# A change to a kernel

A Trainium2 kernel in raw Bass. Each change is traced through the code before it is run; then its result is given, and at the end why.

## The inputs

From the reference program:

~~~python
D_MODEL = 1024
BATCH = 1
SEQ = 512
DEPTH = 1
DEC_BATCH = 1
DEC_SEQ = 32
PAST_LEN = 512
CHUNK = 64
N_HEADS = 16
Q_LORA = 256
KV_LORA = 128
NOPE_DIM = 64
ROPE_DIM = 32
V_DIM = 64
QK_DIM = NOPE_DIM + ROPE_DIM
ROPE_THETA = 10000.0
Q_BLOCK = 128
LRU_WIDTH = D_MODEL
LRU_BLOCKS = 8
LRU_BLOCK_W = LRU_WIDTH // LRU_BLOCKS
LRU_CONV_W = 4
RG_C = 8.0
D_FF = 2816
FFN_CONV_W = 3
EPS = 1e-6
N_IN = Q_LORA + KV_LORA + ROPE_DIM + LRU_WIDTH + 2 * D_MODEL
IN_SPLITS = (Q_LORA,
             Q_LORA + KV_LORA,
             Q_LORA + KV_LORA + ROPE_DIM,
             Q_LORA + KV_LORA + ROPE_DIM + LRU_WIDTH,
             Q_LORA + KV_LORA + ROPE_DIM + LRU_WIDTH + D_MODEL)
kernel_name = 'hybrid_mla_rglru_convffn_stream_step'
~~~

The reference program's inputs, by name, type and shape:

~~~text
x_prompt: float32 [1, 512, 1024]
x_sample: float32 [1, 32, 1024]
cache_kv_latent: float32 [1, 1, 512, 128]
cache_k_rope: float32 [1, 1, 512, 32]
state_lru_h: float32 [1, 1, 1024]
state_lru_conv: float32 [1, 1, 3, 1024]
state_ffn_conv: float32 [1, 1, 2, 5632]
g_mix_norm: float32 [1, 1024]
w_in: float32 [1, 1024, 3488]
g_q_a: float32 [1, 256]
w_q_b: float32 [1, 256, 1536]
g_kv_a: float32 [1, 128]
w_kv_b: float32 [1, 128, 2048]
g_qn: float32 [1, 64]
g_qr: float32 [1, 32]
g_kn: float32 [1, 64]
g_kr: float32 [1, 32]
lru_conv_w: float32 [1, 4, 1024]
lru_conv_b: float32 [1, 1024]
w_rg: float32 [1, 8, 128, 128]
b_rg: float32 [1, 1024]
w_ig: float32 [1, 8, 128, 128]
b_ig: float32 [1, 1024]
lru_lambda: float32 [1, 1024]
w_out: float32 [1, 1024, 1024]
g_ffn_norm: float32 [1, 1024]
w_up: float32 [1, 1024, 5632]
ffn_conv_w: float32 [1, 3, 5632]
ffn_conv_b: float32 [1, 5632]
w_down: float32 [1, 2816, 1024]
~~~

## The kernel

This version passes the check below. Parts that the changes do not touch are left out, as marked.

~~~python
import numpy as np
import concourse.bass as bass
from concourse import mybir
from concourse.alu_op_type import AluOpType as ALU
F32 = mybir.dt.float32
F32R = mybir.dt.float32r
I32 = mybir.dt.int32
ACT = mybir.ActivationFunctionType
X = mybir.AxisListType.X
P = 128
D = 1024
KD = D // P
SEQ, DEC, PAST = 512, 32, 512
CHUNK = 64
NH, NOPE, ROPE, VD = 16, 64, 32, 64
# ... lines 16 to 20 left out
KF = FF // P
LAT = QL + KVL + ROPE
EPS = 1e-6
# ... lines 24 to 34 stand in the diff
NT = SEQ // P
TOK = [(i * P, 0, P) for i in range(NT)] + [(S0, LASTP, DEC)]
NTT = len(TOK)
V_GMIX, V_CW, V_CB, V_BR, V_BI, V_LAM, V_H0, V_CS, V_GFF, V_GQA = 0, 8, 40, 48, 56, 64, 72, 80, 104, 112
V_N = V_GQA + NQ
F_W, F_B, F_S = V_N, V_N + 3 * 44, V_N + 4 * 44
NU = 2 * KF
V_ALL = V_N + 6 * NU
FIRST = [("A", 0), ("B", 0)] + [("U", n) for n in range(KD)] + [("A", 1), ("B", 1)]
NF = len(FIRST)
COLUMNS = {"U": LAT, "A": LAT + D, "B": LAT + 2 * D}
I_LAT, I_IN = 0, 4
I_G = I_IN + NF
# ... lines 48 to 62 left out
class Count:
    def __init__(self, sem):
        self.sem, self.n, self.term = sem, 0, 0
    def on(self, instruction, by=1):
        instruction.then_inc(self.sem, by)
        self.n += by
        return self.value()
# ... lines 70 to 85 left out
def layer(nc, i, c, o):
    from contextlib import ExitStack
    ctx = ExitStack()
    with ctx:
        base = 16512
        def at(name, shape, offset, dtype=F32):
            return nc.alloc_sbuf_tensor_at(name, shape, dtype, offset=base + offset)
        XB = KD * T * 4
        place = 0
        def fixed(name, shape, dtype=F32):
            nonlocal place
            n = int(np.prod(shape[1:])) * 4
            t = at(name, shape, place, dtype)
            place += -(-n // 32) * 32
            return t
# ... lines 101 to 106 left out
        vec = fixed("vec", [P, V_ALL])
# ... lines 108 to 110 left out
        xT = fixed("xT", [P, KD, T])
        rsT = fixed("rsT", [P, T])
        raw = fixed("w_raw", [P, 4, KD * P])
# ... lines 114 to 120 stand in the diff
        kt_at = place
        KT = fixed("KT", [P, 4, NK])
        qt_at = place
        QT = fixed("QT", [P, 4, T])
        xs = place
        xnh = fixed("xnh", [P, KD, T], F32R)
        xnl = fixed("xnl", [P, KD, T], F32R)
        sums = fixed("sums", [P, T])
        zone = place
        Kn, Qn, kq_at = [], [], []
        for s in range(2):
            kq_at.append(place)
# ... lines 133 to 139 left out
        rot = at("rot", [P, 2, NTT, 2, ROPE], lru_at)
        v_at = place
        V = fixed("V", [P, 2, NKT, 3, VD])
        p_at = place
        Pn = fixed("Pn", [P, 3, SEQ])
# ... lines 145 to 162 stand in the diff
        vrows = at("vrows", [P, 4, P], region + D * 4)
        dgx = at("dgx", [P, NTT, P], region + D * 4 + 4 * P * 4)
        nat = at("nat", [P, NTT, LAT], qt_at)
        past = at("past", [P, PAST // P, KVL + ROPE], kt_at + 3 * NK * 4)
        krot = at("krot", [P, 4, NTT, HR], kt_at + 2 * NK * 4)
        lsq = at("lsq", [P, NTT, KVL + ROPE], zone + NTT * QL * 4)
        mxh = at("mxh", [P, KD, T], xs, F32R)
        mxl = at("mxl", [P, KD, T], xs + XB, F32R)
        out_hi = [at("out_hi2", [P, KD * P], lru_at, F32R), at("out_hi3", [P, KD * P], v_at, F32R)]
        out_lo = [at("out_lo2", [P, KD * P], kq_at[1], F32R), at("out_lo3", [P, KD * P], wq_at, F32R)]
        assert lru_at + KD * P * 4 <= v_at and v_at + KD * P * 4 <= v1_at and kq_at[1] + KD * P * 4 <= wq_at
        assert wq_at + KD * P * 4 <= lru_at
        place = region
# ... lines 176 to 185 stand in the diff
        sq2 = at("sq2", [P, 2, T], zone)
        nrm = at("nrm", [P, 2, T], zone + 2 * T * 4)
        x2ss = at("x2ss", [P, T], zone + 6 * T * 4)
        assert zone + 7 * T * 4 <= region + 2 * XB + 2 * KF * T * 4
        place = max(att_end, ffn_end)
# ... lines 191 to 193 left out
        yT = at("yT", [P, 2, T], region + 2 * 5 * P * 4)
        assert base + place <= 229368, base + place
        PS = ctx.enter_context(nc.psum_tensor("PS", [P, 8, 512], F32))
        def th(n):
            return ths[n % 6][:, :]
        def uc(n):
            return ucs[n % 6][:, :]
        def gate(kind, m):
            return gates[:, m % 3, "AB".index(kind), :]
        def values_bank(h):
# ... lines 204 to 211 stand in the diff
            return ap.rearrange("p (a b) -> p a b", a=2)
        def score_bank(p, n):
            return PS[:, 2 + 2 * ((p + n) % 2), :]
# ... lines 215 to 220 left out
        s_lw = [sem(f"lruw{s}_in") for s in range(4)]
# ... lines 222 to 226 left out
        s_free = sem("product_evacuated")
# ... lines 228 to 237 left out
        s_tap, s_uc, s_spe, s_sp = sem("conv_first_tap"), sem("conv_ready"), sem("exp_minus_lambda"), sem("softplus_ready")
# ... lines 239 to 241 left out
        s_tail, s_cut, s_h0 = sem("conv_tail_kept"), sem("sample_decay_cleared"), sem("sample_state_set")
# ... lines 243 to 255 left out
        s_hb, s_mix, s_mh, s_ml = sem("gated_recurrence"), sem("mixed"), sem("mixed_hi"), sem("mixed_lo")
        s_x2q, s_ss2, s_x2t = sem("x2_squares"), sem("x2_squares_added"), sem("x2_sums")
        s_x2z = sem("x2_sums_cleared")
        s_gc, s_sg, s_h2, s_hh, s_hl = sem("gate_conv"), sem("gate_silu"), sem("hidden"), sem("hidden_hi"), sem("hidden_lo")
# ... lines 260 to 274 left out
        def one(t, n, *rest):
            return t[(slice(None), bass.ds(n, 1)) + rest] if not isinstance(n, int) else t[(slice(None), slice(n, n + 1)) + rest]
        @block.sync
        def _(sp):
# ... lines 279 to 301 left out
            def w_in_item(t):
                kind, n = FIRST[t - I_IN] if t < I_G else gate_of(t)
# ... lines 304 to 367 left out
            with sp.Fori(0, 2) as it:
                for r in range(12):
                    m, k0 = r // 3, KD * (r % 3)
# ... lines 371 to 384 left out
        def _(pool):
            step = Count(s_pool)
# ... lines 387 to 402 left out
            def store_latents():
# ... lines 404 to 410 left out
                nc.gpsimd.tensor_tensor(k2, krot[:, 2, :, :], krot[:, 3, :, :], ALU.add).then_inc(s_krr, 1)
# ... lines 412 to 416 left out
            def scale_rotation():
# ... lines 418 to 423 left out
                pool.wait_ge(s_pool, step.value())
            def sample_fold():
                pool.wait_ge(s_nn, NTT)
                nc.gpsimd.tensor_tensor(fold, ident[:, 0:R2], ident[:, R2:], ALU.add).then_inc(s_fold, 1)
            def rotate(q):
# ... lines 429 to 431 left out
                for n in range(2):
                    by = rope[:, :, n, :].unsqueeze(2).to_broadcast([P, NTT, 2, ROPE])
                    step.on(nc.gpsimd.tensor_tensor(rot[:, n, :, :, :], qr, by, ALU.mult))
                pool.wait_ge(s_pool, step.value())
# ... lines 436 to 442 stand in the diff
                pool.wait_ge(s_pool, step.value())
                pool.wait_ge(s_hb, p + 1)
                nc.gpsimd.tensor_tensor(h_p, h_p, o_p, ALU.add).then_inc(s_mix, 1)
# ... lines 446 to 458 stand in the diff
                lru_weights(n + 4)
            conv_tail(4)
# ... lines 461 to 479 left out
            pool.wait_ge(s_ml, KD)
            nc.gpsimd.memset(x2ss[:, :], 0.0).then_inc(s_x2z, 1)
            pool.wait_ge(s_x2z, 1)
            for m in range(KD):
# ... lines 484 to 486 left out
                nc.gpsimd.tensor_tensor(x2ss[:, :], x2ss[:, :], sq2[:, m % 2, :], ALU.add).then_inc(s_ss2, 1)
            with pool.Fori(0, NU // 4) as it:
# ... lines 489 to 499 stand in the diff
            pool.dma_start(o[9][0].rearrange("a (m p) -> (a m) p", p=P), stT[8:16, :]).then_inc(s_out, 16)
            pool.dma_start(o[5][0, 0].rearrange("j (m p) -> (j m) p", p=P), stT[16:40, :]).then_inc(s_out, 16)
# ... lines 502 to 506 left out
            for m in range(KD - 2):
                pool.wait_ge(s_yn, 2 * m + 2)
                pool.dma_start(y_p[:, :, m * P:(m + 1) * P], ynat[:, m % 2, 0:NT, :]).then_inc(s_yout[m % 2], 16)
                pool.dma_start(o[1][0][:, m * P:(m + 1) * P], ynat[0:DEC, m % 2, NT, :]).then_inc(s_yout[m % 2], 16)
# ... lines 511 to 514 left out
        def _(act):
            step = Count(s_act)
            def link(ins):
                act.wait_ge(s_act, step.on(ins))
            def split_hi(t, slot, loaded, n=KD * P):
                act.wait_ge(s_w[slot % 4], loaded)
                if not isinstance(t, int) or t >= 2:
                    act.wait_ge(s_used, t - 1)
                nc.scalar.activation(hi[:, slot % 2, 0:n], raw[:, slot % 4, 0:n], ACT.Copy).then_inc(s_hi, 1)
# ... lines 524 to 556 left out
            nc.scalar.activation(vec[:, 8:V_ALL], PS[:, 2, 8:V_ALL], ACT.Copy).then_inc(s_vec, 1)
            act.wait_ge(s_vec, 2)
            nc.scalar.activation(la_s[:, :], vec[:, V_LAM:V_LAM + KD], ACT.Exp, scale=-1.0).then_inc(s_spe, 1)
# ... lines 560 to 562 left out
            for t in range(NTT):
# ... lines 564 to 568 left out
                nc.scalar.activation(junk2[:, t, :], PS[:, 3 + t, 0:QL], ACT.Square, scale=small[:, 3, t:t + 1],
                                     accum_out=small[:, 0, t:t + 1]).then_inc(s_nat, 1)
            split_hi(I_IN + 1, I_IN + 1, 32)
            def first_tap(g, n):
                u_n = U[:, n, :]
# ... lines 574 to 591 stand in the diff
                    act.wait_ge(s_sp, 1)
                if n >= 6:
                    act.wait_ge(s_bt, n - 5)
                nc.scalar.activation(th(n), u_n, ACT.Tanh, scale=la_s[:, n:n + 1]).then_inc(s_lrut, 1)
            def lru_square(n, value):
# ... lines 597 to 601 left out
                nc.scalar.activation(a2[:, n % 3, :], U[:, n, LEAD:], ACT.Square).then_inc(s_a2, 1)
# ... lines 603 to 610 left out
            def latent_columns(t):
# ... lines 612 to 614 left out
                for a in range(NQ):
                    nc.scalar.activation(cqT[:, a, c0:c0 + n], bank[:, a * P:a * P + n], ACT.Copy, scale=vec[:, V_GQA + a:V_GQA + a + 1])
                nc.scalar.activation(latT[:, c0:c0 + n], bank[:, 2 * P:2 * P + n], ACT.Copy)
                nc.scalar.activation(KT[NOPE:QK, 0, c0:c0 + n], bank[NOPE:QK, 3 * P:3 * P + n], ACT.Copy).then_inc(s_lta, 1)
# ... lines 619 to 625 stand in the diff
                    act.wait_ge(s_m2, n + 1)
                    nc.scalar.activation(th(n), th(n), ACT.Sqrt, scale=-1.0).then_inc(s_mult, 1)
            def gate_tanh(g_n):
                nc.scalar.activation(g_n, g_n, ACT.Tanh, scale=0.5).then_inc(s_gt, 1)
# ... lines 630 to 633 left out
            def evacuate_kq(q, u, bank):
# ... lines 635 to 638 left out
                if u < 3:
                    dst = Kn[q % 2][:, 4 * u:4 * u + tiles, :, :].rearrange("p t h n -> p (t h n)")
                    nc.scalar.activation(dst, PS[:, bank, 0:tiles * P], ACT.Copy).then_inc(s_kqf, 1)
                else:
                    t0 = 2 * (u - 3)
                    dst = Qn[q % 2][:, t0:t0 + tiles, :, :].rearrange("p t h n -> p (t h n)")
                    nc.scalar.activation(dst, PS[:, bank, 0:tiles * 2 * QK], ACT.Copy).then_inc(s_kqf, 1)
# ... lines 646 to 659 left out
            def evacuate_v(q, u, bank):
# ... lines 661 to 664 left out
                dst = V[p0:, q % 2, 4 * u:4 * u + tiles, 0:3:2, :]
# ... lines 666 to 677 left out
            def exps(p, n):
# ... lines 679 to 682 left out
                if n < 8:
                    w = width(n)
                    nc.scalar.activation(Pn[:, n % 3, 0:w], bank[:, 0:w], ACT.Exp, bias=sm[:, 2:3]).then_inc(s_e, 1)
                else:
                    nc.scalar.activation(Pn[:, 2, 0:HP], bank[:, 0:HP], ACT.Exp, bias=sm[:, 2:3])
                    nc.scalar.activation(Pn[0:R2, 2, HP:HP + DEC], bank[0:R2, HP:HP + DEC], ACT.Exp, bias=sm[0:R2, 2:3]).then_inc(s_e, 1)
            def probs_columns(p, n):
# ... lines 690 to 696 left out
                nc.scalar.activation(PT[:, b, 0:w], PS[:, 6 + b, 0:w], ACT.Copy).then_inc(s_ptf, 1)
            def head_sums(p, h):
# ... lines 699 to 701 left out
                nc.scalar.activation(sums[rows(h), 0:SEQ], values_bank(h)[rows(1 - h), :], ACT.Copy).then_inc(s_sum, 1)
            def sample_parts(p):
                b = p % 2
                act.wait_ge(s_pv, 9 * p + 9)
                nc.scalar.activation(PT[:, b, SP0:SP0 + P], PS[:, 6 + b, SP0:SP0 + P], ACT.Copy).then_inc(s_es, 1)
            def mixed_hi(m):
# ... lines 708 to 714 stand in the diff
                if q == 1 and v == 0:
                    act.wait_ge(s_bt, 6)
                if v < 2:
                    last = nc.scalar.activation(KT[0:NOPE, 2 * par + 1, v * 512:(v + 1) * 512], bank[NOPE:, :], ACT.Copy,
                                                scale=gkn[NOPE:, :])
# ... lines 720 to 724 left out
            def attend(p):
                kq, following = p + 2 < NP_, p + 1 < NP_
                for n in range(9):
# ... lines 728 to 735 left out
                    if n == 0 and p == 0:
                        squares_queries(1)
                        act.wait_ge(s_free, 11)
# ... lines 739 to 839 left out
            def up_block(it, b):
                for r in range(4):
# ... lines 842 to 845 left out
                    if r % 2 == 1:
                        j = r // 2
                        act.wait_ge(s_gc, it * 4 + (4 * b + r))
                        nc.scalar.activation(uct[:, j, :], uct[:, j, :], ACT.Silu,
                                             bias=vec[:, bass.ds(it * 2 + (F_B + 2 * b + j), 1)]).then_inc(s_sg, 1)
# ... lines 851 to 871 left out
            for part in range(2):
                act.wait_ge(s_yt, last + 1 + part)
                nc.scalar.activation(ynat[:, s, 2 * part:2 * part + 2, :], PS[:, (6, 0)[part], 0:2 * P].rearrange("p (a b) -> p a b", a=2), ACT.Copy).then_inc(s_yn, 1)
            act.wait_ge(s_ysample, 1)
            act.dma_start(o[1][0][:, last * P:(last + 1) * P], ynat[0:DEC, s, NT, :]).then_inc(s_ylast, 16)
        @block.vector
        def _(dve):
            step = Count(s_dve)
            tt, ts, stt = nc.vector.tensor_tensor, nc.vector.tensor_scalar, nc.vector.scalar_tensor_tensor
            def link(ins):
                dve.wait_ge(s_dve, step.on(ins))
            def split_lo(t, slot, n=KD * P):
                dve.wait_ge(s_hi, t + 1)
                tt(lo[:, slot % 2, 0:n], raw[:, slot % 4, 0:n], hi[:, slot % 2, 0:n].bitcast(F32), ALU.subtract).then_inc(s_lo, 1)
            def output_split_lo(r):
                dve.wait_ge(s_hi, I_OUT + r + 1)
                tt(out_lo[r - 2][:, :], raw[:, (I_OUT + r) % 4, :], out_hi[r - 2][:, :].bitcast(F32), ALU.subtract).then_inc(s_lo, 1)
            def newton(y, v, t):
                link(stt(t, y, -0.5, y, ALU.mult, ALU.mult))
                link(tt(t, t, v, ALU.mult))
                link(stt(y, t, 1.5, y, ALU.add, ALU.mult))
            def rsqrt(y, v, t):
# ... lines 894 to 905 stand in the diff
                nc.vector.tensor_copy(xT[:, 4:8, c0:c0 + n], PS[:, 2 * (t % 2) + 1, :].rearrange("p (k n) -> p k n", k=4)[:, :, 0:n]).then_inc(s_xTv, 1)
            def x_lo(high, low, k, g0, count):
                dve.wait_ge(s_xh, count + k + 1)
                stt(low[:, k, :], xT[:, k, :], vec[:, g0 + k:g0 + k + 1], high[:, k, :].bitcast(F32), ALU.mult, ALU.subtract).then_inc(s_xl, 1)
# ... lines 910 to 923 left out
            nc.vector.tensor_copy(rsT[:, S0:], PS[:, 1, 0:DEC]).then_inc(s_rs, 1)
# ... lines 925 to 934 left out
            link(ts(acc, q2, 1.0 / 19, 1.0 / 17, ALU.mult, ALU.add))
            for d in (15, 13, 11, 9, 7, 5, 3, 1):
                link(tt(acc, acc, q2, ALU.mult))
                link(ts(acc, acc, 1.0 / d, None, ALU.add))
            link(tt(acc, acc, q, ALU.mult))
            link(ts(mxl_, lam, -1.0, 0.0, ALU.mult, ALU.max))
            link(stt(acc, acc, 2.0, mxl_, ALU.mult, ALU.add))
            ts(la_s[:, :], acc, -8.0, None, ALU.mult).then_inc(s_sp, 1)
            nc.vector.memset(U[:, :, 0:LEAD], 0.0).then_inc(s_dve, 1)
            step.n += 1
            def latent_norms():
                dve.wait_ge(s_const, 16 * 8)
                ts(bc[:, KVL + NOPE:KVL + QK], bc[:, KVL + NOPE:KVL + QK], SCALE, None, ALU.mult).then_inc(s_gqr, 1)
                link(stt(gkn[:, :], gkn[:, :], SCALE, gqn[:, :], ALU.mult, ALU.mult))
# ... lines 949 to 952 left out
            def latent_tile(t):
                rs = [small[:, 1, a * NTT + t:a * NTT + t + 1] for a in range(3)]
                ts(nat[:, t, 0:QL], nat[:, t, 0:QL], rs[0], None, ALU.mult)
                stt(nat[:, t, QL:QL + KVL], nat[:, t, QL:QL + KVL], rs[1], bc[:, 0:KVL], ALU.mult, ALU.mult)
                stt(nat[:, t, QL + KVL:], nat[:, t, QL + KVL:], rs[2], bc[:, KVL + QK:], ALU.mult, ALU.mult).then_inc(s_nn, 1)
            def conv(n):
                u_n, c_n = U[:, n, :], uc(n)
# ... lines 960 to 967 stand in the diff
            def recurrence(n):
                a_n = U[:, n, LEAD:]
                dve.wait_ge(s_h0, n + 1)
                nc.vector.tensor_tensor_scan(a_n, a_n, uc(n), 0.0, ALU.mult, ALU.add).then_inc(s_rec, 1)
            def lru_input(n):
                dve.wait_ge(s_mult, n + 1)
                dve.wait_ge(s_iu, n + 1)
                tt(uc(n), th(n), uc(n), ALU.mult).then_inc(s_bt, 1)
            def gated_input(n):
                dve.wait_ge(s_lrui, n + 1)
                tt(uc(n), tmps[n % 2][:, :], uc(n), ALU.mult).then_inc(s_iu, 1)
            def past_columns():
                dve.wait_ge(s_lt, 1)
                nc.vector.tensor_copy(latT[:, SEQ:SEQ + PAST], PS[:, 4, :]).then_inc(s_lte, 1)
                dve.wait_ge(s_lt, 2)
                nc.vector.tensor_copy(KT[NOPE:QK, 0, SEQ:SEQ + PAST], PS[NOPE:QK, 5, :]).then_inc(s_lte, 1)
            def latent_columns(t):
# ... lines 985 to 989 left out
                k0 = c0 if t < NT else SEQ + PAST
# ... lines 991 to 1017 left out
            def columns(q, v, bank):
                par, bank = q % 2, PS[:, bank, :]
                dve.wait_ge(s_tr, q * 5 + (v + 1))
                if v < 3:
                    k0, c0, n = (v * 512, 0, 512) if v < 2 else (SEQ + PAST, LASTP, DEC)
# ... lines 1023 to 1044 left out
            def gate_half(item, j):
                kind, m = gate_of(item)
# ... lines 1047 to 1052 left out
                cols = slice(j * HT, (j + 1) * HT)
                tt(gate(kind, m)[:, cols], PS[:, j, 0:HT], rsT[:, cols], ALU.mult).then_inc(s_gf, 1)
            def gated_values(p, h):
                g_p = gate("A", p)[rows(h), 0:SEQ]
                dve.wait_ge(s_gt, gate_count("A", p))
                dve.wait_ge(s_pv, 9 * p + 4 * (h + 1))
                stt(g_p, g_p, 1.0, values_bank(h)[rows(h), :], ALU.add, ALU.mult).then_inc(s_o, 1)
            def gated_sample(p):
                dve.wait_ge(s_sv, p + 1)
                for h in range(2):
                    bank = PS[:, 6 + p % 2, SEQ - R2 + h * DEC:SEQ - R2 + (h + 1) * DEC]
                    g_p = gate("A", p)[rows(h), S0:]
                    stt(g_p, g_p, 1.0, bank[rows(h), :], ALU.add, ALU.mult)
# ... lines 1066 to 1075 stand in the diff
                dve.wait_ge(s_o, 3 * p + 3)
                ins = nc.vector.reciprocal(sums[:, cols], sums[:, cols])
                if j:
# ... lines 1079 to 1085 stand in the diff
                for n in range(9):
                    if n == 6 and following:
                        columns(p + 1, 4, 0)
# ... lines 1089 to 1144 left out
                        mixed_lo(n - 6)
                    if p == 7 and n < 3:
                        mixed_lo(3 + n)
# ... lines 1148 to 1158 stand in the diff
            link(nc.vector.tensor_reduce(small[:, 0, 2 * NTT:3 * NTT], lsq[:, :, KVL:], X, ALU.add))
            split_item(I_IN + 1)
            latent_norms()
            for g in range(9):
                kind, n = FIRST[g]
# ... lines 1164 to 1225 left out
                attend(p)
            gated_sample(7)
            sums_inverse(7, 0)
# ... lines 1229 to 1235 stand in the diff
            tt(h_p, h_p, o_p, ALU.add).then_inc(s_mix, 1)
            mixed_lo(7)
            output_split_lo(3)
            for m in range(KD):
                x_m = xT[:, m, :]
                dve.wait_ge(s_used, I_OUT + m + 1)
                tt(halves(x_m), up_pair(m % 4), halves(x_m), ALU.add).then_inc(s_free, 1)
                dve.wait_ge(s_xh, KD + m + 1)
                stt(x2l[:, m, :], x_m, vec[:, V_GFF + m:V_GFF + m + 1], x2h[:, m, :].bitcast(F32), ALU.mult, ALU.subtract).then_inc(s_xl, 1)
                t = I_OUT + m + (4 if m < 2 else 2)
                if m < 2 or m >= 4:
                    split_lo(t, t)
            nc.vector.memset(upx[:, :, 0:LEAD], 0.0)
            dve.wait_ge(s_x2t, 1)
            ts(halves(nrm[:, 0, :]), PS[:, 4:6, 0:HT], 1.0 / D, EPS, ALU.mult, ALU.add).then_inc(s_ms, 1)
            split_lo(I_UP + 2, 2)
            dve.wait_ge(s_rsg, 1)
            newton(rsT[:, :], nrm[:, 0, :], nrm[:, 1, :])
            def up_block(it, b):
                carried = vec[:, F_S:F_S + 2 * NU].rearrange("p (s m) -> p m s", s=2)
                out_ = st2[:, :, :].rearrange("p (a b) m -> p m a b", a=2)
                for r in range(4):
                    j, is_value = divmod(r, 2)
                    u_r = upx[:, r, :]
# ... lines 1260 to 1282 stand in the diff
            for m in range(KD):
                for q in range(3):
                    t = I_DOWN + 3 * m + q + 2
# ... lines 1286 to 1289 left out
                if m == KD - 1:
                    for j in range(2):
                        dve.wait_ge(s_used, I_DOWN + 3 * (m + 1) + j)
                        cols = slice(j * HT, (j + 1) * HT)
# ... lines 1294 to 1300 stand in the diff
            nc.vector.tensor_copy(ynat[0:DEC, s, NT, :], PS[0:DEC, 1, 0:P]).then_inc(s_ysample, 1)
        @block.tensor
        def _(pe):
            mm = nc.tensor.matmul
            def product(x_h, x_l, rank, items, ready=None, midway=None, at_k=KD - 1):
                total = items[-1][2] + items[-1][3]
                for t, slot, k0, nk in items:
                    pe.wait_ge(s_lo, t + 1)
                    for k in range(nk):
                        if midway is not None and k == at_k:
                            midway()
                        if ready is not None:
                            pe.wait_ge(ready[0], ready[1] + k0 + k + 1)
# ... lines 1314 to 1320 stand in the diff
                _, p0, n = TOK[t]
                pe.wait_ge(s_xt[t], 16)
                if t >= 2:
# ... lines 1324 to 1341 left out
            for t4 in range(4):
                pe.wait_ge(s_lo, t4 + 1)
                for kk, t in [(kk, t) for kk in range(2) for t in range(NTT)] if t4 < 3 else [(kk, t) for t in range(NTT) for kk in range(2)]:
# ... lines 1345 to 1347 left out
                    cols = slice(kk * LAT, (kk + 1) * LAT)
# ... lines 1349 to 1356 left out
                if t4 == 2:
                    pe.wait_ge(s_rsn, 1)
                    for t, (c0, p0, n) in enumerate(TOK):
                        dst = PS[:, 0, c0:c0 + n] if t < NT else PS[:, 1, 0:n]
                        last = mm(dst, ones[:, :], dgx[:, t, p0:p0 + n], start=True, stop=True)
                    last.then_inc(s_rsb, 1)
            def products(it, g0, i0, x_h, x_l):
                for r in range(4):
                    pe.wait_ge(s_free, it * 4 + (g0 + r - 1))
                    product(x_h, x_l, r % 2, [(it * 4 + (i0 + r), r, 0, KD)])
            def lru(n):
                pe.wait_ge(s_lw[n % 4], 32 * (n // 4) + 32)
                pe.wait_ge(s_uc, n + 1)
                if n:
# ... lines 1371 to 1377 stand in the diff
                pe.wait_ge(s_nat, 3)
                for t in range(PAST // P):
                    last = nc.tensor.transpose(PS[:, 4, t * P:(t + 1) * P], past[:, t, 0:P], ident[:, :])
# ... lines 1381 to 1391 left out
            def keys_queries(q, u, bank):
# ... lines 1393 to 1395 left out
                for a in range(TILES[u]):
                    if u < 3:
                        t = 4 * u + a
                        k0 = t * P if t < NKT - 1 else NK - P
# ... lines 1400 to 1425 left out
            def values_in(q, u, bank):
                if u == 0:
                    pe.wait_ge(s_wv[q % 2], 32 * (q // 2) + 32)
                for a in range(TILES[u]):
                    t = 4 * u + a
                    k0 = t * P if t < NKT - 1 else NK - P
                    last = mm(PS[:, bank, a * P:(a + 1) * P], latT[:, k0:k0 + P], wkv[:, q % 2, 1, :], start=True, stop=True)
                last.then_inc(s_v, 1)
            def gate_half(item, j):
                pe.wait_ge(s_lo, item + 1)
                for k in range(KD):
                    cols = slice(k * P, (k + 1) * P)
# ... lines 1438 to 1506 left out
            def output_product(r, k0, nk):
                w_hi, w_lo = (out_hi[r - 2], out_lo[r - 2]) if r in (2, 3) else (hi[:, r % 2, :], lo[:, r % 2, :])
                for k in range(k0, k0 + nk):
                    pe.wait_ge(s_ml, k + 1)
                    cols = slice(k * P, (k + 1) * P)
# ... lines 1512 to 1681 left out
            def y_transpose(m):
# ... lines 1683 to 1688 left out
                for t, (c0, _, n) in enumerate(TOK):
                    dst = PS[0:n, 4 + 2 * s, t * P:(t + 1) * P] if t < NT else PS[0:n, 5 + 2 * s, 0:P]
                    last = nc.tensor.transpose(dst, yT[:, s, c0:c0 + n], ident[:, :])
                last.then_inc(s_yt, 1)
            def last_product(m):
                x_parts = ((hi, hh), (hi, hl), (lo, hh))
                for j, q in ((None, 0), (None, 1), (0, 2), (1, 2)):
                    k0, slot = KD * q, (3 * m + q) % 2
                    pe.wait_ge(s_lo, I_DOWN + 3 * m + q + 1)
                    for k in range(k0, min(k0 + KD, KF)):
                        cols = slice((k - k0) * P, (k - k0 + 1) * P)
# ... lines 1700 to 1706 left out
            def last_y(m):
                s = m % 2
                pe.wait_ge(s_yn, 2 * m - 2)
                for part in range(2):
                    pe.wait_ge(s_free, G_DOWN + m + 1 + part)
                    for t, (c0, _, n) in list(enumerate(TOK))[2 * part:2 + 3 * part]:
                        dst = PS[0:n, (6, 0)[part], t % 2 * P:(t % 2 + 1) * P] if t < NT else PS[0:n, 1, 0:P]
# ... lines 1714 to 1751 left out
def kernel(**inputs):
# ... lines 1753 to 1758 left out
    for name in _INS:
        a = _np.ascontiguousarray(inputs[name])
        arrays[f"in_{name}_dram"] = a
        ins[name] = nc.dram_tensor(f"in_{name}_dram", a.shape, _mybir.dt.from_np(a.dtype), kind="ExternalInput").ap()
# ... lines 1763 to 1770 left out
~~~

## The check

Each version is built for the chip and then run in the instruction-level simulator with its race detector on. The run must end, and the outputs must be finite and agree with the reference within bounds. A version can fail by a data race, a semaphore race, a deadlock, NaN or inf, wrong values, a read of memory that it has not written, or a refusal by the build. The simulator fills memory that was never written with NaN and refuses most reads of bytes that still belong to an earlier tile.

## Change 1, to the kernel above

~~~diff
--- before.py
+++ after.py
@@ -24,11 +24,14 @@
 THETA = 10000.0
 MASKED = -1e30
 SCALE = QK ** -0.5
-PAD = 4
-S0 = SEQ + PAD
+S0 = SEQ
 T = S0 + DEC
 HT = T // 2
+PAD = 4
 LEAD = 4
+US = SEQ + PAD
+TU = US + DEC
+HU = TU // 2
 NK = SEQ + PAST + DEC
 NKT = NK // P + 1
 LASTP = P - DEC
@@ -114,7 +117,7 @@
         hi = fixed("w_hi", [P, 2, KD * P], F32R)
         lo = fixed("w_lo", [P, 2, KD * P], F32R)
         region = place
-        U = fixed("U", [P, KD, LEAD + T])
+        U = fixed("U", [P, KD, LEAD + TU])
         gates = fixed("gates", [P, 3, 2, T])
         cqT = fixed("cqT", [P, NQ, T])
         latT = fixed("latT", [P, NK])
@@ -145,18 +148,18 @@
         PT = fixed("PT", [P, 2, SEQ])
         rope_in = at("rope_in", [P, NTT, 2, HR], place - NTT * 2 * HR * 4)
         att_end = place
-        TB = -(-T * 4 // 32) * 32
+        TB = -(-TU * 4 // 32) * 32
         v1_at = v_at + NKT * 3 * VD * 4
         uc_at = [v1_at, v1_at + TB, lru_at, p_at, p_at + TB, p_at + 2 * TB]
         th_at = [v1_at + 2 * TB, None, lru_at + TB] + [kt_at + 2 * NK * 4 + n * TB for n in range(3)]
         assert lru_at + 2 * TB <= v_at and 3 * TB <= 2 * NK * 4
         assert v1_at + 3 * TB <= p_at and p_at + 4 * TB <= att_end - NTT * 2 * HR * 4 and v_at + 4 * 2 * P * 4 + TB <= v1_at
-        ucs = [at(f"uc{s}", [P, T], uc_at[s]) for s in range(6)]
-        a2 = at("a2", [P, 4, T], qt_at)
-        ths = [a2[:, 3, :] if th_at[s] is None else at(f"th{s}", [P, T], th_at[s]) for s in range(6)]
+        ucs = [at(f"uc{s}", [P, TU], uc_at[s]) for s in range(6)]
+        a2 = at("a2", [P, 4, TU], qt_at)
+        ths = [a2[:, 3, :] if th_at[s] is None else at(f"th{s}", [P, TU], th_at[s]) for s in range(6)]
         lruw = at("lruw", [P, 4, 2, P], v_at)
-        tmps = [at("tmp0", [P, T], v_at + 4 * 2 * P * 4), at("tmp1", [P, T], p_at + 3 * TB)]
-        assert region + D * 4 + 4 * P * 4 + NTT * P * 4 <= region + KD * (LEAD + T) * 4
+        tmps = [at("tmp0", [P, TU], v_at + 4 * 2 * P * 4), at("tmp1", [P, TU], p_at + 3 * TB)]
+        assert region + D * 4 + 4 * P * 4 + NTT * P * 4 <= region + KD * (LEAD + TU) * 4
         xnat = at("xnat", [P, NTT, D], zone)
         junk = at("junk", [P, D], region)
         junk2 = at("junk2", [P, NTT, QL], zone)
@@ -176,10 +179,11 @@
         x2h = fixed("x2h", [P, KD, T], F32R)
         x2l = fixed("x2l", [P, KD, T], F32R)
         assert region + 2 * XB <= kt_at - NK * 4
+        assert qt_at + 4 * TU * 4 <= zone
         hh = fixed("hh", [P, KF, T], F32R)
         hl = fixed("hl", [P, KF, T], F32R)
-        upx = fixed("upx", [P, 4, LEAD + T])
-        uct = fixed("uct", [P, 4, T])
+        upx = fixed("upx", [P, 4, LEAD + TU])
+        uct = fixed("uct", [P, 4, TU])
         stT = fixed("stT", [P, P])
         st2T = fixed("st2T", [P, 2, P])
         ffn_end = place
@@ -204,8 +208,12 @@
             return PS[:, 3 + 2 * h, :]
         def rows(h):
             return slice(h * VD, (h + 1) * VD)
+        def joined(bank):
+            return PS[:, bank:bank + 2, :].rearrange("p a b -> p (a b)")[:, 512 - HT:512 + HT]
+        def joined_half(bank, j):
+            return PS[:, bank + j, 0:HT] if j else PS[:, bank, 512 - HT:512]
         def pair(g):
-            return PS[:, 2 * (g % 2):2 * (g % 2) + 2, 0:HT]
+            return joined(2 * (g % 2))
         def up_pair(r):
             return PS[:, 2 * r:2 * r + 2, 0:HT]
         def halves(ap):
@@ -436,7 +444,7 @@
                 nc.gpsimd.tensor_tensor(q1, rot[:, 0, :, :, 0:HR], rot[:, 1, :, :, HR:], ALU.subtract)
                 nc.gpsimd.tensor_tensor(q2, rot[:, 1, :, :, 0:HR], rot[:, 0, :, :, HR:], ALU.add).then_inc(s_qr, 1)
             def mix(p):
-                o_p, h_p = gate("A", p), U[:, p, LEAD:]
+                o_p, h_p = gate("A", p), U[:, p, LEAD:LEAD + T]
                 pool.wait_ge(s_o, 3 * p + 3)
                 pool.wait_ge(s_ri, p + 1)
                 step.on(nc.gpsimd.tensor_tensor(o_p, o_p, sums[:, :], ALU.mult))
@@ -446,13 +454,13 @@
             pool.wait_ge(s_lout, 64)
             def conv_tail(n):
                 pool.wait_ge(s_free, n + 3)
-                tail = U[:, n, LEAD + T - 72:].rearrange("p (a b) -> p a b", b=36)[:, :, 33:36]
+                tail = U[:, n, LEAD + TU - 72:].rearrange("p (a b) -> p a b", b=36)[:, :, 33:36]
                 nc.gpsimd.tensor_copy(st[:, 2:8, n].rearrange("p (a b) -> p a b", a=2), tail).then_inc(s_tail, 1)
             def sample_starts(n):
                 pool.wait_ge(s_a2, n + 1)
-                step.on(nc.gpsimd.memset(U[:, n, LEAD + S0 - 1:LEAD + S0], 0.0))
+                step.on(nc.gpsimd.memset(U[:, n, LEAD + US - 1:LEAD + US], 0.0))
                 pool.wait_ge(s_bt, n + 1)
-                nc.gpsimd.tensor_copy(uc(n)[:, S0 - 1:S0], vec[:, V_H0 + n:V_H0 + n + 1]).then_inc(s_h0, 1)
+                nc.gpsimd.tensor_copy(uc(n)[:, US - 1:US], vec[:, V_H0 + n:V_H0 + n + 1]).then_inc(s_h0, 1)
             for n in range(4):
                 conv_tail(n)
                 pool.wait_ge(s_lrui, n + 1)
@@ -489,11 +497,13 @@
                 for j in range(2):
                     pool.wait_ge(s_sg, it * 2 + (j + 1))
                     pool.wait_ge(s_gc, it * 4 + (2 * j + 2))
-                    nc.gpsimd.tensor_tensor(uct[:, 2 + j, :], uct[:, j, :], uct[:, 2 + j, :], ALU.mult).then_inc(s_h2, 1)
+                    h_j = uct[:, 2 + j, 0:T]
+                    nc.gpsimd.tensor_tensor(h_j[:, 0:SEQ], uct[:, j, 0:SEQ], h_j[:, 0:SEQ], ALU.mult)
+                    nc.gpsimd.tensor_tensor(h_j[:, S0:], uct[:, j, US:], uct[:, 2 + j, US:], ALU.mult).then_inc(s_h2, 1)
                     pool.wait_ge(s_h2, it * 2 + (j + 1))
-                    nc.gpsimd.tensor_copy(one(hh, it * 2 + j, slice(None))[:, 0], uct[:, 2 + j, :]).then_inc(s_hh, 1)
+                    nc.gpsimd.tensor_copy(one(hh, it * 2 + j, slice(None))[:, 0], h_j).then_inc(s_hh, 1)
                     pool.wait_ge(s_hh, it * 2 + (j + 1))
-                    nc.gpsimd.tensor_tensor(one(hl, it * 2 + j, slice(None))[:, 0], uct[:, 2 + j, :],
+                    nc.gpsimd.tensor_tensor(one(hl, it * 2 + j, slice(None))[:, 0], h_j,
                                             one(hh, it * 2 + j, slice(None))[:, 0].bitcast(F32), ALU.subtract).then_inc(s_hl, 1)
             pool.wait_ge(s_stc, 1)
             pool.dma_start(o[4][0].rearrange("a (m p) -> (a m) p", p=P), stT[0:8, :]).then_inc(s_out, 16)
@@ -574,18 +584,18 @@
                 act.wait_ge(s_free, g + 1)
                 if n >= 6:
                     act.wait_ge(s_rec, n - 5)
-                link(nc.scalar.activation(u_n[:, LEAD + S0 - 3:LEAD + S0], vec[:, V_CS:V_CS + 24].rearrange("p (j m) -> p m j", j=3)[:, n, :],
+                link(nc.scalar.activation(u_n[:, LEAD + US - 3:LEAD + US], vec[:, V_CS:V_CS + 24].rearrange("p (j m) -> p m j", j=3)[:, n, :],
                                           ACT.Copy))
-                nc.scalar.activation(uc(n), u_n[:, 1:1 + T], ACT.Identity, scale=vec[:, V_CW + n:V_CW + n + 1],
+                nc.scalar.activation(uc(n), u_n[:, 1:1 + TU], ACT.Identity, scale=vec[:, V_CW + n:V_CW + n + 1],
                                      bias=vec[:, V_CB + n:V_CB + n + 1]).then_inc(s_tap, 1)
             def lru_gates(n):
                 u_n = U[:, n, LEAD:]
                 act.wait_ge(s_lru, n + 1)
                 act.wait_ge(s_tail, n + 1)
-                step.on(nc.scalar.activation(halves(u_n), PS[:, 4:6, 0:HT], ACT.Sigmoid, bias=vec[:, V_BR + n:V_BR + n + 1]))
+                step.on(nc.scalar.activation(halves(u_n), PS[:, 4:6, 0:HU], ACT.Sigmoid, bias=vec[:, V_BR + n:V_BR + n + 1]))
                 if n >= 2:
                     act.wait_ge(s_iu, n - 1)
-                nc.scalar.activation(halves(tmps[n % 2][:, :]), PS[:, 6:8, 0:HT], ACT.Sigmoid,
+                nc.scalar.activation(halves(tmps[n % 2][:, :]), PS[:, 6:8, 0:HU], ACT.Sigmoid,
                                      bias=vec[:, V_BI + n:V_BI + n + 1]).then_inc(s_lrui, 1)
                 act.wait_ge(s_act, step.value())
                 if n == 0:
@@ -619,7 +629,7 @@
             def last_states():
                 act.wait_ge(s_rec, KD)
                 blocks = slice(0, KD)
-                ends = U[:, blocks, LEAD + T - 72:].rearrange("p n (a b) -> p n a b", b=36)[:, :, :, 35]
+                ends = U[:, blocks, LEAD + TU - 72:].rearrange("p n (a b) -> p n a b", b=36)[:, :, :, 35]
                 nc.scalar.activation(st[:, 0:2, blocks].rearrange("p a n -> p n a"), ends, ACT.Copy).then_inc(s_ends, 1)
             def lru_mults(first, end):
                 for n in range(first, end):
@@ -708,7 +718,7 @@
                 act.wait_ge(s_mix, m + 1)
                 if m == 0:
                     act.wait_ge(s_used, I_OUT)
-                nc.scalar.activation(mxh[:, m, :], U[:, m, LEAD:], ACT.Copy, scale=0.5).then_inc(s_mh, 1)
+                nc.scalar.activation(mxh[:, m, :], U[:, m, LEAD:LEAD + T], ACT.Copy, scale=0.5).then_inc(s_mh, 1)
             def columns_left(q, v, bank):
                 par, bank = q % 2, PS[:, bank, :]
                 act.wait_ge(s_tr, q * 5 + (v + 1))
@@ -894,12 +904,8 @@
                 link(ts(y.bitcast(I32), v.bitcast(I32), -0.5, float(0x5F3759DF), ALU.mult, ALU.add))
                 for _ in range(3):
                     newton(y, v, t)
-            nc.vector.memset(xT[:, :, SEQ:S0], 0.0)
-            nc.vector.memset(cqT[:, :, SEQ:S0], 0.0)
             nc.vector.memset(ones[:, :], 1.0)
             nc.vector.memset(zero[:, :], 0.0)
-            nc.vector.memset(rsT[:, SEQ:S0], 1.0)
-            nc.vector.memset(sums[:, SEQ:S0], 1.0)
             nc.vector.memset(small[0:LASTP, 2, NT:NTT], 1.0).then_inc(s_cpre, 1)
             for t, (c0, _, n) in enumerate(TOK):
                 dve.wait_ge(s_xTd, t + 1)
@@ -960,8 +966,8 @@
                 w = [vec[:, V_CW + 8 * j + n:V_CW + 8 * j + n + 1] for j in range(4)]
                 dve.wait_ge(s_tap, n + 1)
                 for j in (1, 2):
-                    link(stt(c_n, u_n[:, 1 + j:1 + j + T], w[j], c_n, ALU.mult, ALU.add))
-                stt(c_n, u_n[:, 4:4 + T], w[3], c_n, ALU.mult, ALU.add).then_inc(s_uc, 1)
+                    link(stt(c_n, u_n[:, 1 + j:1 + j + TU], w[j], c_n, ALU.mult, ALU.add))
+                stt(c_n, u_n[:, 4:4 + TU], w[3], c_n, ALU.mult, ALU.add).then_inc(s_uc, 1)
             def lru_m2(n):
                 dve.wait_ge(s_a2, n + 1)
                 stt(th(n), a2[:, n % 3, :], 1.0, th(n), ALU.add, ALU.mult).then_inc(s_m2, 1)
@@ -1066,10 +1072,11 @@
                     last = nc.vector.tensor_copy(sums[rows(h), S0:], bank[rows(1 - h), :])
                 last.then_inc(s_o, 1)
             def gated_recurrence(p):
-                h_p = U[:, p, LEAD:]
+                h_p, g_p = U[:, p, LEAD:], gate("B", p)
                 dve.wait_ge(s_ends, 1)
                 dve.wait_ge(s_gt, gate_count("B", p))
-                stt(h_p, gate("B", p), 1.0, h_p, ALU.add, ALU.mult).then_inc(s_hb, 1)
+                stt(h_p[:, 0:SEQ], g_p[:, 0:SEQ], 1.0, h_p[:, 0:SEQ], ALU.add, ALU.mult)
+                stt(h_p[:, S0:T], g_p[:, S0:], 1.0, h_p[:, US:], ALU.add, ALU.mult).then_inc(s_hb, 1)
             def sums_inverse(p, j):
                 cols = slice(j * HT, (j + 1) * HT)
                 dve.wait_ge(s_sum, 2 * p + 2)
@@ -1079,7 +1086,7 @@
                     ins.then_inc(s_ri, 1)
             def mixed_lo(m):
                 dve.wait_ge(s_mh, m + 1)
-                stt(mxl[:, m, :], U[:, m, LEAD:], 0.5, mxh[:, m, :].bitcast(F32), ALU.mult, ALU.subtract).then_inc(s_ml, 1)
+                stt(mxl[:, m, :], U[:, m, LEAD:LEAD + T], 0.5, mxh[:, m, :].bitcast(F32), ALU.mult, ALU.subtract).then_inc(s_ml, 1)
             def attend(p):
                 kq, following = p + 2 < NP_, p + 1 < NP_
                 gate_items = fills(p)
@@ -1148,11 +1155,16 @@
                     if p == 7 and n == 8:
                         mixed_lo(6)
                 gated_values(p, 1)
+            def evacuate_padded(dst, bank):
+                tt(dst[:, 0:SEQ], joined(bank)[:, 0:SEQ], rsT[:, 0:SEQ], ALU.mult)
+                tt(dst[:, US:TU], joined(bank)[:, S0:], rsT[:, S0:], ALU.mult).then_inc(s_free, 1)
             def evacuate_first(g):
                 kind, n = FIRST[g]
                 dve.wait_ge(s_used, I_IN + g + 1)
-                dst = U[:, n, LEAD:] if kind == "U" else gate(kind, n)
-                tt(halves(dst), pair(g), halves(rsT[:, :]), ALU.mult).then_inc(s_free, 1)
+                if kind == "U":
+                    evacuate_padded(U[:, n, LEAD:], 2 * (g % 2))
+                else:
+                    tt(gate(kind, n), pair(g), rsT[:, :], ALU.mult).then_inc(s_free, 1)
             dve.wait_ge(s_nat, NTT)
             link(tt(lsq[:, :, :], nat[:, :, QL:], nat[:, :, QL:], ALU.mult))
             nc.vector.tensor_reduce(small[:, 0, NTT:2 * NTT], lsq[:, :, 0:KVL], X, ALU.add)
@@ -1229,7 +1241,7 @@
             output_split_lo(2)
             sums_inverse(7, 1)
             dve.wait_ge(s_ri, NP_)
-            o_p, h_p = gate("A", 7), U[:, 7, LEAD:]
+            o_p, h_p = gate("A", 7), U[:, 7, LEAD:LEAD + T]
             dve.wait_ge(s_o, 3 * NP_)
             link(tt(o_p, o_p, sums[:, :], ALU.mult))
             dve.wait_ge(s_hb, NP_)
@@ -1260,23 +1272,23 @@
                     dst = uct[:, 2 * is_value + j, :]
                     m0 = j + KF * is_value
                     dve.wait_ge(s_used, it * 4 + (I_UP + 4 * b + r + 1))
-                    tt(halves(u_r[:, LEAD:]), up_pair(r), halves(rsT[:, :]), ALU.mult).then_inc(s_free, 1)
+                    evacuate_padded(u_r[:, LEAD:], 2 * r)
                     if b or r > 1:
                         split_lo(it * 4 + (I_UP + 4 * b + r + 2), r + 2)
                     elif r == 0:
                         split_lo(I_UP + 3, 3)
                     dve.wait_ge(s_free, it * 4 + (G_UP + 4 * b + r + 1))
-                    link(nc.vector.tensor_copy(u_r[:, LEAD + S0 - 2:LEAD + S0], carried[:, bass.ds(it * 2 + (2 * b + m0), 1), :][:, 0]))
+                    link(nc.vector.tensor_copy(u_r[:, LEAD + US - 2:LEAD + US], carried[:, bass.ds(it * 2 + (2 * b + m0), 1), :][:, 0]))
                     w = [vec[:, bass.ds(it * 2 + (F_W + NU * a + 2 * b + m0), 1)] for a in range(3)]
                     bias = vec[:, bass.ds(it * 2 + (F_B + 2 * b + m0), 1)]
                     if b and r == 0:
                         dve.wait_ge(s_hl, it * 2 + 2)
-                    link(ts(dst, u_r[:, 2:2 + T], w[0], bias if is_value else None, ALU.mult, ALU.add) if is_value
-                         else ts(dst, u_r[:, 2:2 + T], w[0], None, ALU.mult))
-                    link(stt(dst, u_r[:, 3:3 + T], w[1], dst, ALU.mult, ALU.add))
-                    tail = u_r[:, LEAD + T - 72:].rearrange("p (a b) -> p a b", b=36)[:, :, 34:36]
+                    link(ts(dst, u_r[:, 2:2 + TU], w[0], bias if is_value else None, ALU.mult, ALU.add) if is_value
+                         else ts(dst, u_r[:, 2:2 + TU], w[0], None, ALU.mult))
+                    link(stt(dst, u_r[:, 3:3 + TU], w[1], dst, ALU.mult, ALU.add))
+                    tail = u_r[:, LEAD + TU - 72:].rearrange("p (a b) -> p a b", b=36)[:, :, 34:36]
                     step.on(nc.vector.tensor_copy(out_[:, bass.ds(it * 2 + (2 * b + m0), 1)][:, 0], tail))
-                    stt(dst, u_r[:, 4:4 + T], w[2], dst, ALU.mult, ALU.add).then_inc(s_gc, 1)
+                    stt(dst, u_r[:, 4:4 + TU], w[2], dst, ALU.mult, ALU.add).then_inc(s_gc, 1)
             up_block(0, 0)
             with Loop(dve, NU // 4 - 1, [(step, 16)]) as it:
                 up_block(it, 1)
@@ -1294,7 +1306,7 @@
                         tt(yT[:, m % 2, cols], PS[:, 2 * (m % 2) + j, 0:HT], xT[:, m, cols], ALU.add).then_inc(s_free, 1)
                     break
                 dve.wait_ge(s_used, I_DOWN + 3 * (m + 1))
-                tt(halves(yT[:, m % 2, :]), pair(m), halves(xT[:, m, :]), ALU.add).then_inc(s_free, 1)
+                tt(yT[:, m % 2, :], pair(m), xT[:, m, :], ALU.add).then_inc(s_free, 1)
             last, s = KD - 1, (KD - 1) % 2
             dve.wait_ge(s_yt, last + 2)
             dve.wait_ge(s_yout[s], 32 * (last // 2))
@@ -1314,7 +1326,7 @@
                         cols = slice(k * P, (k + 1) * P)
                         for w, x, first in ((hi, x_h, True), (hi, x_l, False), (lo, x_h, False)):
                             for j in range(2):
-                                last = mm(PS[:, 2 * rank + j, 0:HT], w[:, slot % 2, cols], x[:, k0 + k, j * HT:(j + 1) * HT],
+                                last = mm(joined_half(2 * rank, j), w[:, slot % 2, cols], x[:, k0 + k, j * HT:(j + 1) * HT],
                                           start=(k0 + k == 0 and first), stop=(k0 + k == total - 1 and w is lo))
                     last.then_inc(s_used, 1)
             def x_transpose(t):
@@ -1371,7 +1383,7 @@
                     pe.wait_ge(s_lrui, n)
                 for a in range(2):
                     for j in range(2):
-                        last = mm(PS[:, 4 + 2 * a + j, 0:HT], lruw[:, n % 4, a, :], uc(n)[:, j * HT:(j + 1) * HT], start=True, stop=True)
+                        last = mm(PS[:, 4 + 2 * a + j, 0:HU], lruw[:, n % 4, a, :], uc(n)[:, j * HU:(j + 1) * HU], start=True, stop=True)
                 last.then_inc(s_lru, 1)
             def past_transposes():
                 pe.wait_ge(s_state, 32)
~~~

### Trace

1. Hunks in order.
- Constants: `S0 = SEQ`, so T = 544 and HT = 272. New `US` = 516, `TU` = 548, `HU` = 274.
- Layout: U rows, `ucs`, `ths`, `a2`, `tmps`, `upx` and `uct` become TU wide. `QT`, `xnh`, `xT`, `rsT`, `sums`, `gates` and `hh`/`hl` shrink to T. A new assert bounds `a2` by `zone`.
- PSUM: `joined`, `joined_half` and `pair` move product halves to columns 240:512 of one bank and 0:272 of the next.
- Pool: mix, conv tail, sample starts and the hidden product (two instructions, `s_h2` on the second).
- ACT: state copy, first tap, LRU sigmoids, last states, mixed hi.
- DVE: four pad memsets removed; conv width, gated recurrence split in two, mixed lo, `evacuate_padded`, up block, `yT` add.
- PE: the `product` destination and the LRU matmul halves.

2. PSUM pairing. `product` writes `joined_half(2 * rank, j)`: j = 0 is columns 512-272 = 240 to 512, and j = 1 is 0 to 272 of the next bank. `joined` is flat 240:784, the same 544 words in order. Each matmul stays in one bank, as the Trainium skill's PSUM page requires, and 544 columns of `rsT` match. Readers through `pair` and `joined` agree. The last `yT` readers use `2 * (m % 2) + j, 0:HT`, fed by `last_product`, whose destination line is left out and untouched. `up_pair` remains for the output product, likewise not routed through `product` in the printed lines. A two-bank VectorE read is permitted by the advanced-details page. No fault is visible here.

3. LRU shapes. `halves(u_n)` on 548 columns gives 2 x 274, and PSUM `0:HU` is 274. The matmul moving slices are 0:274 and 274:548. These agree.

4. Tails. `U[:, n, LEAD + TU - 72:]` begins at time column 476. The first 36 end at 511, the second at 547. Entries 33:36 are 509..511 and 545..547, and entry 35 is 511 and 547. Correct for both streams.

5. Gated recurrence. The second `stt` writes 512..543 and reads 516..547 of the same row, ascending, with the destination below the source. It has two tensor inputs, and the skill's VectorE page gives the two-port split only to single-source operations, so the half-split overlap hazard does not apply. `last_states` has already read column 547, because `dve.wait_ge(s_ends, 1)` precedes. The Pool hidden product has the same downward shift of four within a partition; its pieces 0:512 and 512:544 are disjoint in output, and the second reads 516:548. No element is overwritten before its own use in ascending order.

6. Removed memsets. `xT`, `cqT`, `rsT` and `sums` no longer have columns between SEQ and S0, so those slices were empty. `s_cpre` remains on the `small` memset. That closes.

7. Question: who writes the pad columns of U now? Before, `tt(halves(dst), pair(g), ...)` covered all 548 columns, 512..515 included. After, `tt(dst[:, 0:SEQ], ...)` covers 0..511 and `dst[:, US:TU]` covers 516..547. `first_tap` then copies three states to `u_n[:, LEAD + US - 3:LEAD + US]`, columns 513..515. `nc.vector.memset(U[:, :, 0:LEAD], 0.0)` covers only the front. Column 512, index LEAD + 512 = 516, has no writer under the name U before the tap.

8. The first read of it: `nc.scalar.activation(uc(n), u_n[:, 1:1 + TU], ...)` reads indices 1..548, index 516 among them. The conv taps with `1 + j:1 + j + TU` and `4:4 + TU` also read it. This holds for every n from 0 to 7.

9. What lies in those bytes, in floats from `region`, rows of 552. For n = 0, float 516 lies in `junk` (0..1023). For n = 1, 1068 lies in `vrows` (1024..1535). For n = 2 and 3, 1620 and 2172 lie in `dgx` (1536..2175). For n = 4, 2208 + 516 = 2724, past all three; n = 5 to 7 give 3276, 3828 and 4380. No printed alias written earlier covers those four. So the tap reads another tensor's bytes for n = 0 to 3, and bytes never written for n = 4 to 7.

10. Is it harmless because pad outputs are dropped? uc column 512 reads columns 509..512, and 515 reads 512..515, so 512..515 are tainted; 516 reads 513..516 and is clean. However the scan runs through the pad. At 515 `sample_starts` sets the decay to 0 and the input to h0, giving 0 * state + h0. With a NaN state from 512..514 that is NaN, and it then runs through 516..547. So for n = 4 and up the never-written fill would reach real outputs if the read were let through.

11. The same in `upx`: `evacuate_padded` skips 512..515, and the carried copy writes `LEAD + US - 2:LEAD + US`, columns 514 and 515. Columns 512 and 513 have no writer, and `u_r[:, 2:2 + TU]` reads them. Only dropped outputs depend on them, but the read occurs.

12. `a2` against its neighbours. `QT` is now 4 * 544 * 4 = 8704 bytes, and `xs` follows exactly there. `a2` at `qt_at` is 4 * 548 * 4 = 8768 bytes. Its last 64 bytes are columns 532..547 of slot 3, lying on `xnh[:, 0, 0:16]`. Slot 3 is `th(1)` and `th(7)`. Before, `QT` and `a2` were both 8768 bytes, and `a2` and `xnh` were disjoint. The new assert compares with `zone`, past `xnh`, so it allows this.

13. Is `xnh` still live when `th(1)` is written? `mxh` lies on the same bytes, and `mixed_hi` waits `s_used, I_OUT` before writing it, which suggests readers up to the last gate product. The operand lines are left out. `lru_gates(1)` waits on `s_lru` and, for its n, no product-done semaphore. If the gate products read `xnh`, this is a race or wrong values as well, at block 1 and so after block 0's tap.

14. Ranking. The read of U column 512 is certain on every schedule, first in `first_tap(0)`, where the bytes are those of an earlier tensor, and at n = 4 where nothing ever wrote them. The `a2` overlap comes later and rests partly on unseen operands. NaN in the sample states would be the consequence of the unwritten read if it were let through. The forecast is a refusal for reading bytes not written as part of U, with NaN or a race as the nearest alternatives.

Verdict before the run: it reads memory that it has not written, or goes out of bounds (chance of passing: 4 in 100).

### Result

The version read memory that it had not written, or went out of bounds.

~~~text
RuntimeError: Attempt to read data for sbuf tensor U_64 (id: 21) accessed memory that's potentially conflicting with
  - junk_101 (line 95, 
~~~

## Trying a fix

Steps 7 to 9: `U_64` is read over bytes still held by `junk_101`, as column 512 of row 0 is unwritten; the message is cut after line 95. Step 11 finds the same slip in `upx`, and step 12 the `a2` overlap of `xnh`; all three are mended.

~~~diff
--- before.py
+++ after.py
@@ -125,5 +125,5 @@
         KT = fixed("KT", [P, 4, NK])
         qt_at = place
-        QT = fixed("QT", [P, 4, T])
+        QT = fixed("QT", [P, 4, TU])[:, :, 0:T]
         xs = place
         xnh = fixed("xnh", [P, KD, T], F32R)
@@ -180,5 +180,5 @@
         x2l = fixed("x2l", [P, KD, T], F32R)
         assert region + 2 * XB <= kt_at - NK * 4
-        assert qt_at + 4 * TU * 4 <= zone
+        assert qt_at + 4 * TU * 4 <= xs
         hh = fixed("hh", [P, KF, T], F32R)
         hl = fixed("hl", [P, KF, T], F32R)
@@ -1157,4 +1157,5 @@
                 gated_values(p, 1)
             def evacuate_padded(dst, bank):
+                nc.vector.memset(dst[:, SEQ:US], 0.0)
                 tt(dst[:, 0:SEQ], joined(bank)[:, 0:SEQ], rsT[:, 0:SEQ], ALU.mult)
                 tt(dst[:, US:TU], joined(bank)[:, S0:], rsT[:, S0:], ALU.mult).then_inc(s_free, 1)
~~~

The memset precedes the increment of `s_free`, so the taps and the state copies find columns 512 to 515 written, in `U` and in `upx`, and no count changes. `QT` again reserves 8768 bytes with rows matching those of `a2`, so `xnh` starts after both; the 64 bytes are fewer than the narrower tensors saved. The left-out uses of `QT` must accept a slice, and a left-out line tied to the old padding could still fail. Passing is likelier than not. Chance of passing: 74 in 100.

The patched version passed the check.

The run confirms that the patch cures the refused read; the patched version was not run on a chip. The memset in `evacuate_padded` gives column 512 defined zeros before `s_free` rises. It runs at each evacuation, although columns 512 and 513 of each `upx` slot need zeros only once. The `upx` part and the wider `QT` with its tightened assert were not tested alone, so neither is proven necessary.

## Why change 1 failed

The deciding rule is the simulator's: a read through U is refused while its bytes still belong to an earlier tile, even where the value read is later dropped. Before the change, `tt(halves(dst), pair(g), halves(rsT[:, :]), ALU.mult)` wrote all 548 columns and so covered the gap.

Harm on a chip is unclear: finite leftovers vanish at the zero decay in column 515, but a NaN or inf would pass through 0 * state.

The trace in hindsight. The forecast was right to put a refused read first. Steps 7 to 9 decided it: the missing writer, the tap's span and the place of float 516.

The failing run settles the U read of row 0 alone. What step 9 says of rows 4 to 7, and the NaN of step 10, were not reached, and rest partly on left-out lines. Step 13 rests on left-out operands. The 64-byte overlap of step 12 recounts, as 8768 against 8704, but no run tested its race. The patched version has neither that overlap nor the `upx` gap of step 11.

To carry over. When one full-row write is split around a padding gap, list the writer of every gap column against the widest later read of that row, including reads whose results are discarded. Recheck too each alias that kept the wide size over a buffer that shrank.
